# A change to a kernel

A Trainium2 kernel in Tile. Each change is traced through the code before it is run; then its result is given, and at the end why.

## The inputs

From the reference program:

~~~python
D_MODEL = 1024
BATCH = 1
SEQ = 256
DEPTH = 1
CHUNK = 64
N_META = 16
D_MIX = D_MODEL
A_WIDTH = D_MIX // 2
A_HEAD_DIM = 64
A_HEADS = A_WIDTH // (2 * A_HEAD_DIM)
B_WIDTH = D_MIX - A_WIDTH
B_KEY_DIM = 128
B_VAL_DIM = 128
B_HEADS = B_WIDTH // B_VAL_DIM
ROPE_THETA = 10000.0
Q_BLOCK = 128
A_QK = A_HEADS * 2 * A_HEAD_DIM
A_V = A_HEADS * 2 * A_HEAD_DIM
B_QF = B_HEADS * B_KEY_DIM
B_IG = B_HEADS * B_VAL_DIM
IN_SPLITS = (A_QK, A_QK, A_V, B_QF, B_QF, B_IG, B_IG)
D_IN = A_QK * 2 + A_V + B_QF * 2 + B_IG * 2
N_EXPERTS = 32
TOP_K = 4
D_EXPERT = D_MODEL
SWIGLU_ALPHA = 1.702
SWIGLU_LIMIT = 7.0
EXPERT_BLOCK = 256
DEEPNORM_ALPHA = (2 * DEPTH) ** 0.25
DEEPNORM_BETA = (8 * DEPTH) ** -0.25
LN_EPS = 1e-5
RMS_EPS = 1e-5
kernel_name = 'hybrid_diffattn_hgrn2_moe_block'
_drawn_inputs = setup_inputs
def setup_inputs(seed: int = 0) -> dict:
    key = jax.random.key(seed)
    ks = jax.random.split(key, 24)
    f32 = jnp.float32
    nrm = lambda k, s: jax.random.normal(k, s, f32)
    return {
        'x': nrm(ks[0], (BATCH, SEQ, D_MODEL)),
        'meta_tokens': nrm(ks[1], (N_META, D_MODEL)),
        'ln_emb_g': 1.0 + 0.02 * nrm(ks[2], (D_MODEL,)),
        'ln_emb_b': 0.02 * nrm(ks[3], (D_MODEL,)),
        'w_in': nrm(ks[4], (DEPTH, D_MODEL, D_IN)) * D_MODEL ** -0.5,
        'lambda_q1': 0.1 * nrm(ks[5], (DEPTH, A_HEAD_DIM)),
        'lambda_k1': 0.1 * nrm(ks[6], (DEPTH, A_HEAD_DIM)),
        'lambda_q2': 0.1 * nrm(ks[7], (DEPTH, A_HEAD_DIM)),
        'lambda_k2': 0.1 * nrm(ks[8], (DEPTH, A_HEAD_DIM)),
        'subln_g': 1.0 + 0.02 * nrm(ks[9], (DEPTH, 2 * A_HEAD_DIM)),
        'hgrn_lb_table': 0.5 * nrm(ks[10], (DEPTH + 1, B_QF)),
        'hgrn_norm_g': 1.0 + 0.02 * nrm(ks[11], (DEPTH, B_VAL_DIM)),
        'w_out': nrm(ks[12], (DEPTH, D_MIX, D_MODEL)) * (D_MIX ** -0.5) * DEEPNORM_BETA,
        'ln1_g': 1.0 + 0.02 * nrm(ks[13], (DEPTH, D_MODEL)),
        'ln1_b': 0.02 * nrm(ks[14], (DEPTH, D_MODEL)),
        'w_router': nrm(ks[15], (DEPTH, D_MODEL, N_EXPERTS)) * D_MODEL ** -0.5,
        'b_router': 0.01 * nrm(ks[16], (DEPTH, N_EXPERTS)),
        'w_gate_up': nrm(ks[17], (DEPTH, N_EXPERTS, D_MODEL, 2 * D_EXPERT)) * D_MODEL ** -0.5,
        'b_gate_up': 0.01 * nrm(ks[18], (DEPTH, N_EXPERTS, 2 * D_EXPERT)),
        'w_down': nrm(ks[19], (DEPTH, N_EXPERTS, D_EXPERT, D_MODEL)) * (D_EXPERT ** -0.5) * DEEPNORM_BETA,
        'b_down': 0.01 * nrm(ks[20], (DEPTH, N_EXPERTS, D_MODEL)),
        'ln2_g': 1.0 + 0.02 * nrm(ks[21], (DEPTH, D_MODEL)),
        'ln2_b': 0.02 * nrm(ks[22], (DEPTH, D_MODEL)),
    }
def setup_inputs(seed=0):
    import zlib
    import numpy as np
    out = dict(_drawn_inputs(seed))
    spreads = {}
    factors = {'lambda_q1': 8.0,
     'subln_g': 3.368,
     'hgrn_lb_table': 2.848,
     'hgrn_norm_g': 4.573,
     'b_router': 3.047,
     'b_gate_up': 8.0,
     'b_down': 8.0,
     'ln2_g': 2.745,
     'ln2_b': 2.828}
    for name, (base, spread) in spreads.items():
        noise = np.random.default_rng([zlib.crc32(name.encode()), seed]).standard_normal(out[name].shape)
        drawn = base * np.exp(spread * noise) if base else spread * noise
        out[name] = jnp.asarray(drawn.astype(out[name].dtype))
    for name, factor in factors.items():
        out[name] = (out[name] * factor).astype(out[name].dtype)
    return out
~~~

## The kernel

This version passes the check below. Parts that the changes do not touch are left out, as marked.

~~~python
import math
from contextlib import ExitStack
import numpy as np
import concourse.bacc as bacc
import concourse.bass as bass
import concourse.tile as tile
from concourse import mybir
from concourse.bass_utils import run_bass_kernel_spmd
F32 = mybir.dt.float32
F32R = mybir.dt.float32r
I32 = mybir.dt.int32
U32 = mybir.dt.uint32
AF = mybir.ActivationFunctionType
OP = mybir.AluOpType
PSUM = mybir.MemoryType.PSUM if hasattr(mybir, "MemoryType") else bass.MemoryType.PSUM
P = 128
D = 1024
T = 256
NM = 16
L = T + NM
NE = 32
SL = 64
KT = D // P
ALPHA = 2.0 ** 0.25
LAM0 = 0.8 - 0.6 * math.exp(0.0)
EPS = 1e-5
RING, RAW, SPL, T1, T4 = 6, 4, 3, 9, 4
PIECES = ([j for m in range(4) for j in (16 + m, 12 + m)] + [20, 21, 22, 23, 24, 25, 26, 27]
          + [j for m in range(4) for j in (m, 4 + m)] + [8, 9, 10, 11])
HEADS = [4, 5, 6, 7, 0, 1, 2, 3]
C_ID, C_TRI, C_ONE, C_IOTA, C_IOTA1 = 0, 128, 256, 384, 416
C_KC = C_IOTA1 + P
C_KR, C_GRP, C_SEL = C_KC + 2, C_KC + 2 + NE, C_KC + 4 + NE
C_CAP = C_SEL + 2 * 2
NC_CONST = C_CAP + NE
E_ROT, E_COS = 0, 128
E_SIN, E_MSK = E_COS + L, E_COS + 2 * L
NC_MIX = E_MSK + 5 * 64
V_EG, V_EB, V_SUB, V_HN, V_LB, V_LAM, V_G1, V_B1 = 0, 8, 16, 17, 18, 26, 30, 38
NC_VEC, NC_VEC0 = 46, 16
STEPS = """
# ... lines 42 to 73 left out
NS = 2
UNITS = [(64, (0, 1)), (32, (28, 29, 30, 31)), (128, (2,)), (64, (18, 19)), (64, (16, 17)), (64, (14, 15)), (64, (12, 13)),
# ... lines 76 to 114 left out
def build(ctx, tc, x, meta, consts_d, mixc_d, vecs_d, rows_d, win_d, wout_d, wr_d, br_d, bgu_d, bdn_d, wexp_d, out):
    nc = tc.nc
    cpool = ctx.enter_context(tc.tile_pool(name="cpool", bufs=1))
    small = ctx.enter_context(tc.tile_pool(name="small", bufs=2))
    ps = ctx.enter_context(tc.tile_pool(name="ps", bufs=2, space=bass.MemoryType.PSUM))
# ... lines 120 to 122 left out
    wpool = wst.enter_context(tc.tile_pool(name="wpool", bufs=1, side="right"))
    rawst = ExitStack()
    pool = rawst.enter_context(tc.tile_pool(name="pro", bufs=1, side="right"))
    ring = ctx.enter_context(tc.tile_pool(name="ring", bufs=RING))
    def slot(name):
        return ring.tile([P, 4096], F32, name=name, tag="w")
    c4, c1, c2, c3 = (slot("c%d" % i) for i in range(4))
    def bank(tag):
        return ps.tile([P, 512], F32, name="ps_" + tag, tag=tag, bufs=4 if tag == "s" else 2)
    def t1(name, shape=(P, L), dt=F32):
        return cpool.tile(list(shape), dt, name=name, tag="t1", bufs=T1)
    def t4(name, shape=(P, D), dt=F32):
        return cpool.tile(list(shape), dt, name=name, tag="t4", bufs=T4)
    h = cpool.tile([P, 2, D], F32, name="h")
    con = cpool.tile([P, NC_CONST], F32, name="con")
    vec = cpool.tile([P, NC_VEC], F32, name="vec")
    mixc = pool.tile([P, NC_MIX], F32, name="mixc")
# ... lines 140 to 142 left out
    def fetch(i):
        t = pool.tile([P, 1024], F32, name="wraw", tag="raw", bufs=RAW)
        nc.sync.dma_start(t, win_d[i] if i < 28 else wout_d[i - 28])
        wraw[i] = t
    parts = {}
    def split(i):
        raw = wraw.pop(i)
        hi = wpool.tile([P, 1024], F32R, name="whi", tag="hi", bufs=SPL)
        lo = wpool.tile([P, 1024], F32R, name="wlo", tag="lo", bufs=SPL)
        nc.scalar.copy(hi, raw)
        nc.vector.tensor_tensor(lo, raw, hi.bitcast(F32), op=OP.subtract)
        parts[i] = (hi, lo)
        if i + RAW < 36:
            fetch(i + RAW)
    epst = cpool.tile([P, 1], F32, name="epst")
    nc.vector.memset(epst, EPS)
    warm = small.tile([P, 1], F32, name="warm", bufs=1)
# ... lines 160 to 166 left out
    ident = con[:, C_ID:C_ID + P]
    ones = con[:, C_ONE:C_ONE + P]
    for i in range(RAW):
        fetch(i)
    wr = cpool.tile([P, KT, NE], F32, name="wr")
    br = cpool.tile([1, NE], F32, name="br")
    brb = cpool.tile([P, NE], F32, name="brb")
    bgu = cpool.tile([P, 2, 512], F32R, name="bgu")
# ... lines 175 to 177 left out
    def row_bcast(r, name):
        t = pool.tile([P, D], F32, name=name, tag="raw", bufs=RAW)
        nc.sync.dma_start(t, bass.AP(tensor=rows_d.tensor, offset=rows_d.offset + r * D, ap=[[0, P], [1, D]]))
        return t
    def ln_stats(src, n, nm):
        st = small.tile([P, 2, 6], F32, name="st_" + nm, tag="st", bufs=3)
        for c in range(2):
            nc.vector.bn_stats(st[:n, c, :], src[:, c * 512:(c + 1) * 512])
        mv = small.tile([P, 2], F32, name="mv_" + nm, tag="mv", bufs=3)
        nc.vector.bn_aggr(mv[:n], st[:n])
        sd = small.tile([P, 1], F32, name="sd_" + nm, tag="sd", bufs=3)
        nc.scalar.activation(sd[:n], mv[:n, 1:2], AF.Sqrt, bias=epst[:n], scale=1.0)
        rs = small.tile([P, 1], F32, name="rs_" + nm, tag="rs", bufs=3)
        nc.vector.reciprocal(rs[:n], sd[:n])
        return mv[:n, 0:1], rs[:n]
    hH = c1[:, 0:KT * L].bitcast(F32R).rearrange("p (k t) -> p k t", k=KT)
    hL7 = pool.tile([P, L], F32R, name="hL7")
# ... lines 195 to 198 left out
    def keep_busy(dst, n):
        for _ in range(n):
            nc.tensor.matmul(dst, ident, ident, start=True, stop=True)
    keep_busy(tb[7][:, 384:512], 9)
    for src, n, c0, more in ((hm[:, :], NM, 0, 2), (h[:, 0, :], P, NM, 5), (h[:, 1, :], P, NM + P, 4)):
        mu, rs = ln_stats(src, n, "e")
        if c0 > NM:
            nmr = small.tile([P, 1], F32, name="nmr")
# ... lines 207 to 220 left out
    lb = cpool.tile([P, 4], F32, name="lb")
    olb = cpool.tile([P, 4], F32, name="olb")
    nlam = cpool.tile([P, 1], F32, name="nlam")
    sub8 = cpool.tile([P, 1], F32, name="sub8")
    def bounds():
        nc.sync.dma_start(vec[:, NC_VEC0:], vecs_d[:, NC_VEC0:])
        lbd = small.tile([P, 4], F32, name="lbd", bufs=1)
        nc.vector.tensor_tensor(lbd, vec[:, V_LB:V_LB + 4], vec[:, V_LB + 4:V_LB + 8], op=OP.subtract)
        nc.scalar.activation(lb, lbd, AF.Sigmoid)
        nc.vector.tensor_scalar(olb, lb, -1.0, 1.0, op0=OP.mult, op1=OP.add)
        nc.vector.tensor_scalar(sub8, vec[:, V_SUB:V_SUB + 1], 1.0 - LAM0, None, op0=OP.mult)
    def lam():
        lp = small.tile([64, 2], F32, name="lp", bufs=1)
        nc.vector.tensor_tensor(lp, vec[0:64, V_LAM:V_LAM + 2], vec[0:64, V_LAM + 2:V_LAM + 4], op=OP.mult)
        b = bank("g")
        nc.tensor.matmul(b[:, 0:2], ones[0:64, :], lp, start=True, stop=True)
        le = small.tile([P, 2], F32, name="le", bufs=1)
        nc.scalar.activation(le, b[:, 0:2], AF.Exp)
        nc.vector.scalar_tensor_tensor(nlam, le[:, 1:2], -LAM0, le[:, 0:1], op0=OP.add, op1=OP.subtract)
# ... lines 240 to 260 left out
    def residual():
        eg, eb = row_bcast(0, "eg"), row_bcast(1, "eb")
        for a in range(2):
            nc.vector.tensor_tensor(h[:, a, :], h[:, a, :], eg, op=OP.mult)
            nc.vector.tensor_tensor(h[:, a, :], h[:, a, :], eb, op=OP.add)
    rc, rings = [0], []
    def chunk(src, parts=1):
        i = rc[0]
        rc[0] += 1
        j = i if i < RING + 4 else (i - RING - 4) % (RING + 3)
        if i == RING + 1:
            t = cpool.tile([P, 4096], F32, name="wchunk", tag="yacc")
        elif j < RING:
            t = ring.tile([P, 4096], F32, name="wchunk", tag="w")
        else:
            t = rings[0 if j == RING else 1].tile([P, 4096], F32, name="wchunk", tag="w")
        for j in range(parts):
            js = slice(j * 4096 // parts, (j + 1) * 4096 // parts)
            nc.sync.dma_start(t[:, js], src[:, js])
        return t
    def project(i, n, post):
        whi, wlo = parts.pop(i)
        b = bank("pj")
        for k in range(KT):
            ks = slice(k * P, (k + 1) * P)
            for j, (w, v) in enumerate(((whi, hH[:, k]), (whi, hL[k]), (wlo, hH[:, k]))):
                nc.tensor.matmul(b[:, 0:n], w[:, ks], v[:, L - n:L], start=(k == 0 and j == 0),
                                 stop=(k == KT - 1 and j == 2))
        post(b[:, 0:n])
    def both(i):
        bs = []
        for q in range(2):
            bs.append((bank("g" if q else "pj"), parts.pop(i + q)) + posts[i + q])
        for k in range(KT):
            ks = slice(k * P, (k + 1) * P)
            for b, (whi, wlo), n, _ in bs:
                for j, (w, v) in enumerate(((whi, hH[:, k]), (whi, hL[k]), (wlo, hH[:, k]))):
                    nc.tensor.matmul(b[:, 0:n], w[:, ks], v[:, L - n:L], start=(k == 0 and j == 0),
                                     stop=(k == KT - 1 and j == 2))
        for b, _, n, post in bs:
            post(b[:, 0:n])
    def part(c, o, n, rows=P):
        return c[0:rows, o:o + n]
# ... lines 304 to 306 left out
    Tns = [part(c3, 3584, 512), pool.tile([P, 256], F32, name="Tn1")]
    Tmns = [pool.tile([P, 32], F32, name="Tmn%d" % i) for i in range(2)]
    Tm = pool.tile([P, 4, NM], F32, name="Tm")
    Km = pool.tile([P, 4, NM], F32, name="Km")
# ... lines 311 to 313 left out
    vmt = pool.tile([P, 512], F32, name="vm")
# ... lines 315 to 324 left out
    def pad(i):
        if i == 0:
            nc.gpsimd.memset(part(c4, 1024, 1024), 0.0)
            nc.gpsimd.memset(vmt, 0.0)
        else:
            nc.gpsimd.memset(part(c3, 3424, 512), 0.0)
    def take(bufs, key):
        turn[key] = turn.get(key, -1) + 1
        return bufs[turn[key] % len(bufs)]
    yHL = cpool.tile([P, 2, 8, T], F32R, name="yHL", tag="yacc")
    yH, yL = yHL[:, 0], yHL[:, 1]
    def post_f(m):
        def post(b):
            s, s2 = t1("sgf"), t1("sgn")
            nc.scalar.activation(s, b, AF.Sigmoid)
            nc.scalar.activation(s2, b, AF.Sigmoid, scale=-1.0)
            lo, hi = olb[:, m:m + 1], lb[:, m:m + 1]
            nc.vector.tensor_scalar(Tm[:, m, :], s[:, 0:NM], lo, hi, op0=OP.mult, op1=OP.add)
            nc.vector.tensor_scalar(Tx[:, m, :], s[:, NM:L], lo, hi, op0=OP.mult, op1=OP.add)
            nc.vector.tensor_scalar(Km[:, m, :], s2[:, 0:NM], lo, None, op0=OP.mult)
            nc.vector.tensor_scalar(Kx[:, m, :], s2[:, NM:L], lo, None, op0=OP.mult)
        return post
    def post_q(m):
        def post(b):
            s = t1("sgq")
            nc.scalar.activation(s[:, 0:T], b, AF.Sigmoid)
            nc.vector.scalar_tensor_tensor(Qx[:, m, :], b, float(P) ** -0.5, s[:, 0:T], op0=OP.mult, op1=OP.mult)
        return post
    def post_g(m):
        def post(b):
            s = t1("sgg")
            nc.scalar.activation(s[:, 0:T], b, AF.Sigmoid)
            nc.vector.tensor_tensor(sg[:, m, :], b, s[:, 0:T], op=OP.mult)
        return post
    st = {}
    def hg_diag():
        for c in range(2):
            b = bank("s")
            for j in range(4):
                i = c * 4 + j
                nc.tensor.matmul(b[:, j * P:(j + 1) * P], Kx[:, i // 2, (i % 2) * P:(i % 2 + 1) * P],
                                 Qx[:, i // 2, (i % 2) * P:(i % 2 + 1) * P], start=True, stop=True)
            nc.vector.tensor_tensor(ATd.rearrange("p h a t -> p (h a) t")[:, c * 4:(c + 1) * 4, :],
                                    b.rearrange("p (i t) -> p i t", t=P),
                                    ident[:, None, :].to_broadcast([P, 4, P]), op=OP.mult)
        nc.vector.tensor_tensor(Qf, Qf, Tf, op=OP.mult)
        st["T"], st["Tm"] = Tf, Tm.rearrange("p h t -> p (h t)")
# ... lines 372 to 415 left out
    def hg_meta():
        for c in range(2):
            b = bank("s")
            for j in range(2):
                nc.tensor.matmul(b[0:NM, j * T:(j + 1) * T], Km[:, 2 * c + j, :], Qx[:, 2 * c + j, :],
                                 start=True, stop=True)
            nc.scalar.copy(ATm[0:NM, 2 * c:2 * c + 2, :].rearrange("p h t -> p (h t)"), b[0:NM])
    def post_v(nm, m):
        def post(b):
            s = take(vts, "vt")
            nc.scalar.copy(s, b)
            vals[nm, m] = s
        return post
    def v_turn(nm, m):
        vx, vm = vals[nm]
        s = vals.pop((nm, m))
        c = bank("g")
        nc.tensor.transpose(c[0:NM, 0:P], s[:, 0:NM], ident)
        for a in range(2):
            nc.tensor.transpose(c[:, P + a * P:2 * P + a * P], s[:, NM + a * P:NM + (a + 1) * P], ident)
        nc.vector.tensor_copy(vm[0:NM, m * P:(m + 1) * P], c[0:NM, 0:P])
        nc.vector.tensor_copy(vx[:, :, m * P:(m + 1) * P], c[:, P:3 * P].rearrange("p (a t) -> p a t", a=2))
    rp = {}
    def post_r(key, n):
        def post(b):
            s = take(rss, "rs")
            nc.scalar.copy(s[:, 0:n], b)
            rp[key] = s
        return post
    def rope(key, dst, m, n):
        s = rp.pop(key)
        c = bank("g")
        nc.tensor.matmul(c[:, 0:n], mixc[:, E_ROT:E_ROT + P], s[:, 0:n], start=True, stop=True)
        t = t1("rt")
        nc.vector.tensor_tensor(t[:, 0:n], c[:, 0:n], mixc[:, E_SIN + L - n:E_SIN + L], op=OP.mult)
        nc.vector.tensor_tensor(s[:, 0:n], s[:, 0:n], mixc[:, E_COS + L - n:E_COS + L], op=OP.mult)
        nc.vector.tensor_tensor(dst[:, m, :], s[:, 0:n], t[:, 0:n], op=OP.add)
    os = {}
    def square(row, o):
        ss = small.tile([P, 2], F32, name="ss", bufs=3)
        for a in range(2):
            sq = t1("sq")
            nc.scalar.activation(sq[:, 0:P], o[:, a, :], AF.Square, accum_out=ss[:, a:a + 1])
        os[row] = (o, ss)
    def fin(row):
        o, ss = os.pop(row)
        nc.scalar.activation(ss, ss, AF.Sqrt, bias=epst, scale=1.0 / P)
# ... lines 463 to 473 left out
        else:
            nc.scalar.mul(yH[:, row, :], c, sub8)
            nc.vector.scalar_tensor_tensor(yL[:, row, :], c, sub8, yH[:, row, :].bitcast(F32), op0=OP.mult,
                                           op1=OP.subtract)
    aT = {}
    def scores(hh, a):
        nk = NM + P * (a + 1)
        sc = [bank("s")[:, 0:nk] for m in range(2)]
        for m in range(2):
            nc.tensor.matmul(sc[m], qT[m * 64:(m + 1) * 64, hh, a * P:(a + 1) * P],
                             kT[m * 64:(m + 1) * 64, hh, 0:nk], start=True, stop=True)
        mx = small.tile([P, 2], F32, name="mx", bufs=3)
        for m in range(2):
            nc.vector.memset(sc[m][0:64, nk - 64:nk], -1e30)
            nc.vector.tensor_reduce(mx[:, m:m + 1], sc[m], axis=mybir.AxisListType.X, op=OP.max)
        nc.vector.tensor_scalar(mx, mx, -0.125, None, op0=OP.mult)
        p = take(prs, "pr")
        z = small.tile([P, 2], F32, name="z", bufs=3)
        for m in range(2):
            nc.scalar.activation(p[:, m, 0:nk], sc[m], AF.Exp, bias=mx[:, m:m + 1], scale=0.125,
                                 accum_out=z[:, m:m + 1])
        nc.vector.reciprocal(z, z)
        nc.vector.tensor_tensor(z[:, 1:2], z[:, 1:2], nlam, op=OP.mult)
        nc.vector.tensor_scalar(p[:, 1, 0:nk], p[:, 1, 0:nk], z[:, 1:2], None, op0=OP.mult)
        nc.vector.scalar_tensor_tensor(p[:, 0, 0:nk], p[:, 0, 0:nk], z[:, 0:1], p[:, 1, 0:nk],
                                       op0=OP.mult, op1=OP.add)
        aT[hh, a] = p
    def a_turn(hh, a):
        p = aT.pop((hh, a))
        if a == 0:
            aT[hh] = (take(aTms, "aTm"), take(aT0s, "aT0"))
        aTm, aT0 = aT[hh]
        c = bank("g")
        nc.tensor.transpose(c[0:NM, 0:P], p[:, 0, 0:NM], ident)
        for s in range(a + 1):
            nc.tensor.transpose(c[:, (s + 1) * P:(s + 2) * P], p[:, 0, NM + s * P:NM + (s + 1) * P], ident)
        nc.scalar.copy(aTm[0:NM, a * P:(a + 1) * P], c[0:NM, 0:P])
        nc.scalar.copy(aT0[:, a * P:(2 * a + 1) * P], c[:, P:(a + 2) * P])
    def token_major(row, terms):
        o = bank("s")[:, 0:T].rearrange("p (a v) -> p a v", a=2)
        for a in range(2):
            for j, (w, v) in enumerate(terms[a]):
                nc.tensor.matmul(o[:, a, :], w, v, start=(j == 0), stop=(j == len(terms[a]) - 1))
        square(row, o)
    def out_a(hh):
        aTm, aT0 = aT.pop(hh)
        va, vam = vals["a"]
        hs = slice(hh * P, (hh + 1) * P)
        token_major(hh, [[(aTm[:, 0:P], vam[:, hs]), (aT0[:, 0:P], va[:, 0, hs])],
                         [(aTm[:, P:T], vam[:, hs]), (aT0[:, P:T], va[:, 0, hs]), (aT0[:, T:T + P], va[:, 1, hs])]])
    def out_b(hh):
        vb, vbm = vals["b"]
        hs = slice(hh * P, (hh + 1) * P)
        token_major(4 + hh, [[(ATm[:, hh, 0:P], vbm[:, hs]), (ATd[:, hh, 0, :], vb[:, 0, hs])],
                             [(ATm[:, hh, P:T], vbm[:, hs]), (ATx[:, hh, :], vb[:, 0, hs]),
                              (ATd[:, hh, 1, :], vb[:, 1, hs])]])
# ... lines 530 to 538 left out
    def prefetch(n):
        for _ in range(n):
            pre.append(chunk(wexp_d[len(pre)]))
    def begin(a):
        mix.append([bank("s" if a else "pj") for _ in range(2)])
    def mixin(a, n):
        k = HEADS[n]
        whi, wlo = parts[28 + n]
        for c in range(2):
            cs = slice(c * 512, (c + 1) * 512)
            for j in range(3):
                y = (yL if j == 1 else yH)[:, k]
                nc.tensor.matmul(mix[a][c], y[:, a * P:(a + 1) * P], (wlo if j == 2 else whi)[:, cs],
                                 start=(n == 0 and j == 0), stop=(n == KT - 1 and j == 2))
    def close():
        rawst.close()
        rings.append(ctx.enter_context(tc.tile_pool(name="ring2", bufs=1)))
    do = dict(both=both, project=lambda i: project(i, *posts[i]), split=split, prefetch=prefetch, fold=router_fold, residual=residual,
              diagonal=hg_diag, lam=lam, level=hg_level, meta=hg_meta, out_a=out_a, out_b=out_b, norm=fin, scores=scores,
              turn=a_turn, values_a=lambda m: v_turn("a", m), values_b=lambda m: v_turn("b", m), begin=begin, mix=mixin, pad=pad,
              rope_q=lambda m: rope(("q", m), qT, m, T), rope_k=lambda m: rope(("k", m), kT, m, L), close=close)
    bounds()
    split(2)
# ... lines 562 to 565 left out
    rings.append(ctx.enter_context(tc.tile_pool(name="ring3", bufs=2, side="right")))
    prefetch(3)
    msk = cpool.tile([P, 2, NE], F32, name="msk")
    gat = cpool.tile([P, 2, NE], F32, name="gat")
    psm = cpool.tile([P, 2, NE], F32, name="psm")
    hTs, mus = {}, {}
    def total1(a):
        ha = h[:, a, :]
        for c in range(2):
            cs = slice(c * 512, (c + 1) * 512)
            nc.vector.scalar_tensor_tensor(ha[:, cs], ha[:, cs], ALPHA, mix[a][c], op0=OP.mult, op1=OP.add)
        mus[a] = ln_stats(ha, P, "l1")
    def turn1(a):
        hTs[a] = t4("h1T", (P, KT, P))
        for c in range(2):
            b = bank("s")
            for k in range(4):
                nc.tensor.transpose(b[:, k * P:(k + 1) * P], h[:, a, (c * 4 + k) * P:(c * 4 + k + 1) * P], ident)
            (nc.vector.tensor_copy if a and c else nc.scalar.copy)(hTs[a][:, c * 4:c * 4 + 4, :],
                                                                   b.rearrange("p (k t) -> p k t", t=P))
    lg = bank("g").rearrange("p (a q e) -> p a q e", a=2, q=8)
    def logits(a, ks):
        for k in ks:
            nc.tensor.matmul(lg[:, a, 0:4, :], hTs[a][:, k, :], wr[:, k, None, :].to_broadcast([P, 4, NE]),
                             start=(k == 0), stop=(k == KT - 1))
    ls = small.tile([P, 2, NE], F32, name="lgs", bufs=1)
    m8 = small.tile([P, 2, 8], F32, name="m8", bufs=1)
    def choose(a):
        nc.vector.scalar_tensor_tensor(ls[:, a, :], lg[:, a, 0, :], mus[a][1], brb, op0=OP.mult, op1=OP.add)
        i8 = small.tile([P, 8], U32, name="i8")
        nc.vector.max(m8[:, a, :], ls[:, a, :])
        nc.vector.max_index(i8, m8[:, a, :], ls[:, a, :])
        f8 = small.tile([P, 8], F32, name="f8")
        nc.vector.tensor_copy(f8, i8)
        eq = small.tile([P, 4, NE], F32, name="eq", bufs=1)
        nc.vector.tensor_tensor(eq, con[:, None, C_IOTA:C_IOTA + NE].to_broadcast([P, 4, NE]),
                                f8[:, 0:4][:, :, None].to_broadcast([P, 4, NE]), op=OP.is_equal)
        nc.vector.tensor_reduce(msk[:, a, :], eq.rearrange("p j e -> p e j"), axis=mybir.AxisListType.X, op=OP.add)
    cn = bank("g")[:, 0:2 * NE].rearrange("p (a e) -> p a e", a=2)
    def position(a):
        nc.tensor.matmul(cn[:, a, :], con[:, C_TRI:C_TRI + P], msk[:, a, :], start=True, stop=(a == 0))
        if a:
            nc.tensor.matmul(cn[:, a, :], ones, msk[:, 0, :], start=False, stop=True)
        nc.vector.scalar_tensor_tensor(psm[:, a, :], cn[:, a, :], 1.0, msk[:, a, :], op0=OP.add, op1=OP.mult)
    def normal(a):
        mu, rs = mus[a]
        nmr = small.tile([P, 1], F32, name="nmr")
        nc.vector.scalar_tensor_tensor(nmr, mu, -1.0, rs, op0=OP.mult, op1=OP.mult)
        nc.scalar.activation(h[:, a, :], h[:, a, :], AF.Identity, bias=nmr, scale=rs)
    def weigh(a):
        nm = small.tile([P, 1], F32, name="nm")
        nc.vector.tensor_scalar(nm, m8[:, a, 0:1], -1.0, None, op0=OP.mult)
        ex = small.tile([P, NE], F32, name="ex")
        nc.scalar.activation(ex, ls[:, a, :], AF.Exp, bias=nm, scale=1.0)
        e4 = small.tile([P, 4], F32, name="e4")
        zz = small.tile([P, 1], F32, name="zz")
        nc.scalar.activation(e4, m8[:, a, 0:4], AF.Exp, bias=nm, scale=1.0, accum_out=zz)
        nc.vector.reciprocal(zz, zz)
        nc.vector.scalar_tensor_tensor(gat[:, a, :], ex, zz, msk[:, a, :], op0=OP.mult, op1=OP.mult)
    def hot(pc, n, w):
        G = t1("G", (P, 2, n, w))
        nc.vector.tensor_tensor(G, con[:, None, None, C_IOTA1:C_IOTA1 + w].to_broadcast([P, 2, n, w]),
                                pc[:, :, :, None].to_broadcast([P, 2, n, w]), op=OP.is_equal)
        return G
    def hot1(G, pc, n, a):
        w = P // n
        nc.vector.tensor_tensor(G[:, a], con[:, None, C_IOTA1:C_IOTA1 + w].to_broadcast([P, n, w]),
                                pc[:, a, :][:, :, None].to_broadcast([P, n, w]), op=OP.is_equal)
    def gather(G, amid=None):
        XT = t4("XT", (P, KT, P))
        ns = G.shape[2] * G.shape[3]
        bs = [bank("s") for _ in range(2)]
        for a in range(2):
            for k in range(KT):
                if amid and (a, k) == (0, 6):
                    amid()
                nc.tensor.matmul(bs[k // 4][:, k % 4 * P:k % 4 * P + ns], h[:, a, k * P:(k + 1) * P],
                                 G[:, a].rearrange("p n w -> p (n w)"), start=(a == 0 and k % 4 == 0),
                                 stop=(a == 1 and k % 4 == 3))
        for k in range(KT):
            src, gk, bk = bs[k // 4][:, k % 4 * P:k % 4 * P + ns], vec[:, V_G1 + k:V_G1 + k + 1], vec[:, V_B1 + k:V_B1 + k + 1]
            if k >= 4:
                nc.vector.tensor_scalar(XT[:, k, 0:ns], src, gk, bk, op0=OP.mult, op1=OP.add)
            else:
                nc.scalar.activation(XT[:, k, 0:ns], src, AF.Identity, bias=bk, scale=gk)
        return XT
    def gated(G, gc):
        Gg = t1("Gg", G.shape)
        nc.vector.tensor_tensor(Gg, G, gc[:, :, :, None].to_broadcast(G.shape), op=OP.mult)
        return Gg
    def turned(Gg):
        cb = bank("g")
        ns = Gg.shape[2] * Gg.shape[3]
        for a in range(2):
            nc.tensor.transpose(cb[0:ns, a * P:(a + 1) * P], Gg[:, a].rearrange("p n w -> p (n w)"), ident)
        C = t1("C", (P, 2, P))
        nc.vector.tensor_copy(C[0:ns], cb[0:ns, 0:T].rearrange("p (a t) -> p a t", a=2))
        return C[0:ns]
    def swiglu(gu):
        g = t1("g", (P, 256))
        up = t1("up", (P, 256))
        sgm = t1("sgm", (P, 256))
        nc.vector.tensor_scalar(g, gu[:, 0:256], 7.0, None, op0=OP.min)
        nc.scalar.activation(sgm, g, AF.Sigmoid, scale=1.702)
        nc.vector.tensor_scalar(up, gu[:, 256:512], 7.0, -7.0, op0=OP.min, op1=OP.max)
        nc.vector.scalar_tensor_tensor(up, up, 1.0, g, op0=OP.add, op1=OP.mult)
        nc.vector.tensor_tensor(up, up, sgm, op=OP.mult)
        return up
    def act_turn(up):
        tr = bank("g")
        for c in range(2):
            nc.tensor.transpose(tr[:, c * P:(c + 1) * P], up[:, c * P:(c + 1) * P], ident)
        at = t1("at", (P, 2, P))
        nc.vector.tensor_copy(at, tr[:, 0:256].rearrange("p (c s) -> p c s", c=2))
        return at
    def bias_of(src, w):
        t = t1("sel", (P, 256), F32R)
        k = 6 if w == 32 else 2
        src = src[:, 2:4] if k == 2 and src.shape[1] == 6 else src
        nc.gpsimd.tensor_copy(t[:, 0:k * w].rearrange("p (j w) -> p j w", j=k), src.to_broadcast([P, k, w]))
        return t[:, 0:k * w]
    def expert64(X, Y, u, w, sel, amid=()):
        def then(p):
            for q, f in amid:
                if p == q:
                    f()
        def gate_up(pp, half=None):
            gu = bank("pj")
            nc.tensor.matmul(gu, sel, bgu[:, pp], start=True, stop=False)
            for kh in range(2):
                wv = w(pp * 2 + kh).rearrange("p (k c) -> p k c", k=4)
                for k in range(4):
                    for ab in range(2):
                        nc.tensor.matmul(gu[ab * 64:(ab + 1) * 64, :], X[:, kh * 4 + k, u * SL:(u + 1) * SL],
                                         wv[:, k, ab * 512:(ab + 1) * 512], start=False, stop=(kh == 1 and k == 3))
                if half and kh == 0:
                    half()
                then(pp * 2 + kh)
            return swiglu(gu)
        def down(c):
            wv = w(4 + c).rearrange("p (f c) -> p f c", f=KT)
            for f in range(KT):
                if len(aTs) == f // 4:
                    aTs.append(act_turn(ups[1]))
                for ab in range(2):
                    nc.tensor.matmul(dn[c][ab * 64:(ab + 1) * 64, 0:256],
                                     aTs[f // 4][:, f % 2, f // 2 % 2 * 64:f // 2 % 2 * 64 + 64],
                                     wv[:, f, ab * 256:(ab + 1) * 256], start=(f == 0), stop=(f == KT - 1))
                if c == 1 and f == 1:
                    then(6)
            for ab in range(2):
                nc.scalar.copy(
                    Y[u * 64:(u + 1) * 64, c * 512 + ab * 256:c * 512 + (ab + 1) * 256],
                    dn[c][ab * 64:(ab + 1) * 64, 0:256])
        ups = [gate_up(0)]
        aTs = []
        ups.append(gate_up(1, lambda: aTs.append(act_turn(ups[0]))))
        then(4)
        if any(p == 4 for p, _ in amid):
            aTs.append(act_turn(ups[1]))
        dn = [bank("pj") for _ in range(2)]
        down(0)
        then(5)
        down(1)
    def expert128(X, Y, w, sel, amid=()):
        def then(p):
            for q, f in amid:
                if p == q:
                    f()
        def gate_up(pp):
            gus = [bank("s" if pp else "pj") for _ in range(2)]
            for ab in range(2):
                nc.tensor.matmul(gus[ab], sel[:, ab * P:(ab + 1) * P], bgu[:, pp], start=True, stop=False)
            for kh in range(2):
                wv = w(pp * 2 + kh).rearrange("p (k c) -> p k c", k=4)
                for ab in range(2):
                    for k in range(4):
                        nc.tensor.matmul(gus[ab], X[:, kh * 4 + k, :], wv[:, k, ab * 512:(ab + 1) * 512],
                                         start=False, stop=(kh == 1 and k == 3))
                then(pp * 2 + kh)
            return [swiglu(g) for g in gus]
        def down(c):
            wv = w(4 + c).rearrange("p (f c) -> p f c", f=KT)
            for f in range(KT):
                nc.tensor.matmul(dn[c], aT[f // 2][:, f % 2, :], wv[:, f, :], start=(f == 0), stop=(f == KT - 1))
            (nc.vector.tensor_copy if c else nc.scalar.copy)(Y[:, c * 512:(c + 1) * 512], dn[c])
        ups = gate_up(0)
        ups += gate_up(1)
        aT = [act_turn(v) for v in ups[0:2]]
        then(4)
        aT += [act_turn(v) for v in ups[2:4]]
        dn = [bank("pj") for _ in range(2)]
        down(0)
        then(5)
        down(1)
    def expert32(X, Y, u, w, sel, amid=()):
        def then(p):
            for q, f in amid:
                if p == q:
                    f()
        us = slice(u * 32, (u + 1) * 32)
        gu = bank("pj")
        for pp in range(2):
            nc.tensor.matmul(gu, sel[:, 64 - 64 * pp:192 - 64 * pp], bgu[:, pp], start=(pp == 0), stop=False)
        for kh in range(2):
            wv = [w(pp * 2 + kh).rearrange("p (k c) -> p k c", k=4) for pp in range(2)]
            for k in range(4):
                for q in range(4):
                    nc.tensor.matmul(gu[q * 32:(q + 1) * 32, :], X[:, kh * 4 + k, us],
                                     wv[q // 2][:, k, q % 2 * 512:(q % 2 + 1) * 512], start=False,
                                     stop=(kh == 1 and k == 3))
            then(kh * 2)
            then(kh * 2 + 1)
        up = swiglu(gu)
        then(4)
        at = act_turn(up)
        dn = bank("pj")
        wv = [w(4 + c).rearrange("p (f c) -> p f c", f=KT) for c in range(2)]
        for f in range(KT):
            for q in range(4):
                nc.tensor.matmul(dn[q * 32:(q + 1) * 32, 0:256], at[:, f % 2, f // 2 * 32:(f // 2 + 1) * 32],
                                 wv[q // 2][:, f, q % 2 * 256:(q % 2 + 1) * 256], start=(f == 0), stop=(f == KT - 1))
            if f == 3:
                then(5)
        for q in range(4):
            nc.scalar.copy(Y[us, q * 256:(q + 1) * 256], dn[q * 32:(q + 1) * 32, 0:256])
    def spread(q):
        row = late["both"][:, 2 + q, :]
        for c in range(2):
            b = bank("s")
            nc.tensor.matmul(b, ones[0:1, :], row[0:1, c * 512:(c + 1) * 512], start=True, stop=True)
            nc.scalar.copy(row[:, c * 512:(c + 1) * 512], b)
    def combine(C, Y):
        acc = late["both"]
        for a in range(2):
            for c in range(2):
                cs = slice(c * 512, (c + 1) * 512)
                o = bank("s")
                nc.tensor.matmul(o, C[:, a, :], Y[0:C.shape[0], cs], start=True, stop=True)
                nc.vector.tensor_tensor(acc[:, a, cs], acc[:, a, cs], o, op=OP.add)
    def dynamic(e6, parts=1):
        return lambda i: chunk(wexp_d[bass.ds(e6 + i, 1)].rearrange("a p c -> p (a c)"), parts if i > 2 else 1)
    def weights(r, parts=1):
        if r < NS:
            return lambda i: pre[r * 6 + i] if r * 6 + i < len(pre) else chunk(wexp_d[r * 6 + i])
        return dynamic(nc.sync.value_load(ordi[0:1, r:r + 1], min_val=0, max_val=(NE - 1) * 6), parts)
    perm = small.tile([P, NE], F32, name="perm", bufs=1)
    cc = small.tile([P, 1], F32, name="cc", bufs=1)
    ordi = cpool.tile([1, 65], I32, name="ordi")
    sels = cpool.tile([P, 6, NE], F32, name="sels")
    psms = cpool.tile([P, 2, NE], F32, name="psms")
    gats = cpool.tile([P, 2, NE], F32, name="gats")
    def ranks():
        b = bank("g")
        for a in range(2):
            for q in range(4):
                nc.tensor.matmul(b[q * NE:(q + 1) * NE, 0:1], msk[:, a, :], ones[:, 0:1], start=(a == 0), stop=(a == 1))
        for a in range(2):
            nc.tensor.matmul(b[:, NE:2 * NE], ones, msk[:, a, :], start=(a == 0), stop=(a == 1))
        nc.vector.tensor_copy(cc, b[:, 0:1])
        kc = small.tile([P, 1], F32, name="kc", bufs=1)
        nc.vector.scalar_tensor_tensor(kc, cc, float(NE), con[:, C_KC:C_KC + 1], op0=OP.mult, op1=OP.add)
        kr = small.tile([P, NE], F32, name="kr", bufs=1)
        nc.vector.scalar_tensor_tensor(kr, b[:, NE:2 * NE], float(NE), con[:, C_KR:C_KR + NE], op0=OP.mult, op1=OP.add)
        rk = small.tile([P, 1], F32, name="rk", bufs=1)
        nc.vector.tensor_scalar(kr, kr, kc, 0.0, op0=OP.is_gt, op1=OP.add, accum_out=rk)
        nc.vector.tensor_scalar(perm, con[:, C_IOTA:C_IOTA + NE], rk, None, op0=OP.is_equal)
    def places():
        b = bank("g")
        nc.tensor.matmul(b[0:1, 0:NE], con[0:NE, C_KC + 1:C_KC + 2], perm[0:NE, :], start=True, stop=True)
        nc.tensor.matmul(b[0:1, NE:2 * NE], cc[0:NE, :], perm[0:NE, :], start=True, stop=True)
        ordf = small.tile([1, 65], F32, name="ordf", bufs=1)
        nc.vector.tensor_copy(ordf[:, 0:NE], b[0:1, 0:NE])
        nc.vector.tensor_tensor(ordf[:, NE:2 * NE], b[0:1, NE:2 * NE], con[0:1, C_CAP:C_CAP + NE], op=OP.is_gt)
        nc.vector.tensor_reduce(ordf[:, 64:65], ordf[:, NE:2 * NE], axis=mybir.AxisListType.X, op=OP.max)
        nc.vector.tensor_copy(ordi, ordf)
    late = {}
    def gates_turn():
        late["bdn"] = bdn = t4("bdn", (NE + 1, D))
        nc.scalar.dma_start(bdn[0:NE], bdn_d)
        nc.scalar.dma_start(bdn[NE:NE + 1], rows_d[3:4])
        late["gT"] = gT = t1("gT", (NE + 1, T))
        nc.vector.memset(gT[NE:NE + 1], ALPHA)
        for a in range(2):
            gt = bank("g")
            nc.tensor.transpose(gt[0:NE, 0:P], gat[:, a, :], ident)
            nc.scalar.copy(gT[0:NE, a * P:(a + 1) * P], gt[0:NE, 0:P])
    def places_turn():
        late["pT"] = pT = t1("pT", (NE, 2, P))
        for a in range(2):
            b = bank("g")
            nc.tensor.transpose(b[0:NE, 0:P], psm[:, a, :], ident)
            nc.scalar.copy(pT[:, a, :], b[0:NE, 0:P])
    def sort():
        pT, gT = late.pop("pT"), late["gT"]
        for q in range(6):
            nc.vector.tensor_scalar(sels[:, q, :], perm, con[:, C_GRP + q - 2:C_GRP + q - 1] if 2 <= q < 4 else 0.0, None,
                                    op0=OP.mult)
        for a in range(2):
            b = bank("g")
            nc.tensor.matmul(b[:, 0:NE], pT[:, a, :], perm[0:NE, :], start=True, stop=True)
            nc.tensor.matmul(b[:, NE:2 * NE], gT[0:NE, a * P:(a + 1) * P], perm[0:NE, :], start=True, stop=True)
            nc.vector.tensor_copy(psms[:, a, :], b[:, 0:NE])
            nc.vector.tensor_copy(gats[:, a, :], b[:, NE:2 * NE])
    def load_rows():
        late["both"] = acc = cpool.tile([P, 4, D], F32, name="acc", tag="yacc")
        for q in range(2):
            nc.scalar.dma_start(acc[0:1, 2 + q, :], rows_d[4 + q:5 + q, :])
        nc.scalar.dma_start(acc[0:1, 0, :], rows_d[2:3, :])
    def begin_acc():
        acc, bdn, gT = late["both"], late.pop("bdn"), late.pop("gT")
        for c in range(2):
            cs = slice(c * 512, (c + 1) * 512)
            g1 = bank("s")
            nc.tensor.matmul(g1, ones[0:1, :], acc[0:1, 0, cs], start=True, stop=True)
            for a in (1, 0):
                nc.vector.scalar_tensor_tensor(acc[:, a, cs], h[:, a, cs], ALPHA, g1, op0=OP.mult, op1=OP.mult)
        for a in range(2):
            for c in range(2):
                cs = slice(c * 512, (c + 1) * 512)
                b = bank("s")
                nc.tensor.matmul(b, gT[:, a * P:(a + 1) * P], bdn[:, cs], start=True, stop=True)
                nc.vector.tensor_tensor(acc[:, a, cs], acc[:, a, cs], b, op=OP.add)
    total1(0)
    turn1(0)
# ... lines 891 to 899 left out
    G = t1("G", (P, 2, 2, SL))
# ... lines 901 to 904 left out
    XT = gather(G, lambda: (position(1), hot1(G, psm[:, :, 0:2], 2, 1)))
    total, Cs, Ys, Gs = {}, {}, {}, {}
    coming = {0: XT}
    def span(i):
        return slice(UNITS[i][1][0], UNITS[i][1][-1] + 1)
    def one_hots(i):
        Gs[i] = hot(psms[:, :, span(i)], len(UNITS[i][1]), UNITS[i][0])
        coming[i] = gather(Gs[i])
    def slot_gates(i):
        Cs[i] = turned(gated(Gs[i], gats[:, :, span(i)]))
    def weigh_first():
        for a in range(2):
            weigh(a)
        Gs[0] = gated(G, gat[:, :, 0:2])
    def turn_first():
        gates_turn()
        Cs[0] = turned(Gs[0])
    def begin_total():
        for a in range(2):
            total[a] = [bank("s") for _ in range(2)]
            for c in range(2):
                nc.tensor.matmul(total[a][c], ident, late["both"][:, a, c * 512:(c + 1) * 512], start=True, stop=False)
    def add_total(i, c):
        for a in range(2):
            nc.tensor.matmul(total[a][c], Cs[i][:, a, :], Ys[i][:, c * 512:(c + 1) * 512], start=False, stop=(i == end))
    chosen = {}
    def choose_bias(i, r):
        src = con[:, C_SEL:C_SEL + 2 * NS].rearrange("p (j r) -> p j r", j=2) if r < NS else sels
        chosen[r] = bias_of(src[:, :, r:r + 1], UNITS[i][0])
    line = [(i, r) for i, (_, unit) in enumerate(UNITS) for r in unit]
    choose_bias(*line.pop(0))
    end = len(UNITS) - 1
    for i, (w, unit) in enumerate(UNITS):
        XT = coming.pop(i)
        Ys[i] = t4("Y")
        for u, r in enumerate(unit):
            amid = []
            if u == 0 and i and i < end:
                amid.append((4, lambda: combine(Cs.pop(i - 1), Ys.pop(i - 1))))
            if u == 0 and i == end:
                amid += [(c, lambda c=c: add_total(end - 1, c)) for c in range(2)]
            if u and i == end:
                amid.append((6, lambda: add_total(end, 0)))
            if i in (end - 2, end - 1) and u == len(unit) - 1:
                amid.append((3, lambda: spread(i - end + 2)))
            if i == 0:
                amid += [(0, ranks), (0, weigh_first), (1, places), (2, turn_first), (2, places_turn), (3, sort)] if u == 0 else []
            if i == 0 and u == 1:
                amid.append((3, load_rows))
            if i == 1 and u == 0:
                amid.insert(0, (2, begin_acc))
            if u == len(unit) - 1 and i == end - 1:
                amid += [(1, lambda: one_hots(end)), (4, begin_total), (5, lambda: slot_gates(end))]
            elif u == len(unit) - 1 and i < end:
                amid += [(4, lambda: one_hots(i + 1)), (5, lambda: slot_gates(i + 1))]
            sel = chosen.pop(r)
            if line:
                j, q = line.pop(0)
                choose_bias(j, q)
            if w == 32:
                expert32(XT, Ys[i], u, weights(r), sel, amid)
            elif w == 64:
                expert64(XT, Ys[i], u, weights(r, 4 if i == end and u else 1), sel, amid)
            else:
                expert128(XT, Ys[i], weights(r), sel, amid)
    add_total(end, 1)
    ov = out.rearrange("(a p) d -> p a d", p=P)
    acc = late["both"]
    def finish(src):
        g2, b2 = acc[:, 2, :], acc[:, 3, :]
        st = small.tile([P, 2, 2, 6], F32, name="st_l2", bufs=1)
        mv = small.tile([P, 2, 2], F32, name="mv_l2", bufs=1)
        rs = small.tile([P, 2], F32, name="rs_l2", bufs=1)
        nmr = small.tile([P, 2], F32, name="nmr_l2", bufs=1)
        for c in range(2):
            for a in range(2):
                nc.vector.bn_stats(st[:, a, c, :], src(a, c))
                if c:
                    nc.vector.bn_aggr(mv[:, a, :], st[:, a])
                    nc.scalar.activation(rs[:, a:a + 1], mv[:, a, 1:2], AF.Sqrt, bias=epst, scale=1.0)
        res = [t4("res") for _ in range(2)]
        for a in range(2):
            nc.vector.reciprocal(rs[:, a:a + 1], rs[:, a:a + 1])
            nc.vector.scalar_tensor_tensor(nmr[:, a:a + 1], mv[:, a, 0:1], -1.0, rs[:, a:a + 1], op0=OP.mult, op1=OP.mult)
        for a in range(2):
            nc.scalar.activation(res[a][:, 0:512], src(a, 0), AF.Identity, bias=nmr[:, a:a + 1], scale=rs[:, a:a + 1])
        for a in range(2):
            f0, f1 = res[a][:, 0:512], res[a][:, 512:1024]
            nc.vector.scalar_tensor_tensor(f1, src(a, 1), mv[:, a, 0:1], g2[:, 512:1024], op0=OP.subtract, op1=OP.mult)
            nc.vector.scalar_tensor_tensor(f1, f1, rs[:, a:a + 1], b2[:, 512:1024], op0=OP.mult, op1=OP.add)
            eng = nc.vector if a else nc.gpsimd
            eng.tensor_tensor(f0, f0, g2[:, 0:512], op=OP.mult)
            eng.tensor_tensor(f0, f0, b2[:, 0:512], op=OP.add)
            for c, f in ((0, f0), (1, f1)):
                (nc.scalar if c else nc.sync).dma_start(ov[:, a, c * 512:(c + 1) * 512], f)
    finish(lambda a, c: total[a][c])
    for a in range(2):
        for c in range(2):
            nc.scalar.copy(acc[:, a, c * 512:(c + 1) * 512], total[a][c])
    order.close()
    anyv = nc.values_load(ordi[0:1, 64:65], min_val=0, max_val=1)
    with tc.If(anyv > 0):
        with tc.For_i(0, NE, 1) as r:
            ovr = nc.values_load(ordi[0:1, bass.ds(r + NE, 1)], min_val=0, max_val=1)
            with tc.If(ovr > 0):
                pc = small.tile([P, 2, 1], F32, name="pc", bufs=1)
                gc = small.tile([P, 2, 1], F32, name="gc", bufs=1)
                sc = small.tile([P, 6, 1], F32, name="sc", bufs=1)
                nc.vector.tensor_copy(pc, psms[:, :, bass.ds(r, 1)])
                nc.vector.tensor_tensor(gc, pc, con[:, None, bass.ds(r + C_CAP, 1)].to_broadcast([P, 2, 1]), op=OP.is_gt)
                nc.vector.tensor_tensor(gc, gc, gats[:, :, bass.ds(r, 1)], op=OP.mult)
                nc.vector.tensor_copy(sc, sels[:, :, bass.ds(r, 1)])
                e6 = nc.sync.value_load(ordi[0:1, bass.ds(r, 1)], min_val=0, max_val=(NE - 1) * 6)
                for base in (0, P):
                    if base:
                        nc.vector.tensor_scalar(pc, pc, float(-base), None, op0=OP.add)
                    G = hot(pc, 1, P)
                    XT = gather(G)
                    C = turned(gated(G, gc))
                    Y = t4("Y")
                    expert128(XT, Y, dynamic(e6), bias_of(sc, P))
                    combine(C, Y)
        finish(lambda a, c: acc[:, a, c * 512:(c + 1) * 512])
def layouts(i):
    f = lambda a: np.ascontiguousarray(np.asarray(a))
    x = f(i["x"]).reshape(T, D)
    vec = np.zeros((P, NC_VEC), np.float32)
# ... lines 1032 to 1045 left out
    bgu = np.tile(f(i["b_gate_up"])[0].reshape(NE, 2, 2, 256, 2).transpose(2, 0, 1, 4, 3).reshape(64, 2, 512), (2, 1, 1))
# ... lines 1047 to 1054 left out
def kernel(**inputs):
    nc = bacc.Bacc("TRN2", target_bir_lowering=False, num_devices=1)
    arrays, args = {}, []
    for name, a in layouts(inputs).items():
        a = np.ascontiguousarray(a)
        arrays["in_" + name] = a
        args.append(nc.dram_tensor("in_" + name, a.shape, mybir.dt.from_np(a.dtype), kind="ExternalInput").ap())
    out = nc.dram_tensor("out_0", (T, D), F32, kind="ExternalOutput").ap()
    with tile.TileContext(nc) as tc, ExitStack() as ctx:
        build(ctx, tc, *args, out)
    r = run_bass_kernel_spmd(nc, [arrays], core_ids=[0])
    return r.results[0]["out_0"].reshape(1, T, D)
~~~

## The check

Each version is built for the chip and then run in the instruction-level simulator with its race detector on. The run must end, and the outputs must be finite and agree with the reference within bounds. A version can fail by a data race, a semaphore race, a deadlock, NaN or inf, wrong values, a read of memory that it has not written, or a refusal by the build. The simulator fills memory that was never written with NaN and refuses most reads of bytes that still belong to an earlier tile. Tile gives a tile its slot at its first write; tiles of one tag take their slots in the order in which the code first writes them, while other ready work may be reordered; a deadlock over slots is found when the kernel is built.

## Change 1, to the kernel above

~~~diff
--- before.py
+++ after.py
@@ -684,7 +684,7 @@
         src = src[:, 2:4] if k == 2 and src.shape[1] == 6 else src
         nc.gpsimd.tensor_copy(t[:, 0:k * w].rearrange("p (j w) -> p j w", j=k), src.to_broadcast([P, k, w]))
         return t[:, 0:k * w]
-    def expert64(X, Y, u, w, sel, amid=()):
+    def expert64(X, Y, u, w, sel, amid=(), last=False):
         def then(p):
             for q, f in amid:
                 if p == q:
@@ -714,7 +714,7 @@
                 if c == 1 and f == 1:
                     then(6)
             for ab in range(2):
-                nc.scalar.copy(
+                (nc.vector.tensor_copy if last and c and ab else nc.scalar.copy)(
                     Y[u * 64:(u + 1) * 64, c * 512 + ab * 256:c * 512 + (ab + 1) * 256],
                     dn[c][ab * 64:(ab + 1) * 64, 0:256])
         ups = [gate_up(0)]
@@ -804,7 +804,7 @@
                 nc.tensor.matmul(o, C[:, a, :], Y[0:C.shape[0], cs], start=True, stop=True)
                 nc.vector.tensor_tensor(acc[:, a, cs], acc[:, a, cs], o, op=OP.add)
     def dynamic(e6, parts=1):
-        return lambda i: chunk(wexp_d[bass.ds(e6 + i, 1)].rearrange("a p c -> p (a c)"), parts if i > 2 else 1)
+        return lambda i: chunk(wexp_d[bass.ds(e6 + i, 1)].rearrange("a p c -> p (a c)"), parts if i > 2 else min(parts, 2) if i else 1)
     def weights(r, parts=1):
         if r < NS:
             return lambda i: pre[r * 6 + i] if r * 6 + i < len(pre) else chunk(wexp_d[r * 6 + i])
@@ -924,8 +924,8 @@
             total[a] = [bank("s") for _ in range(2)]
             for c in range(2):
                 nc.tensor.matmul(total[a][c], ident, late["both"][:, a, c * 512:(c + 1) * 512], start=True, stop=False)
-    def add_total(i, c):
-        for a in range(2):
+    def add_total(i, c, tiles=(0, 1)):
+        for a in tiles:
             nc.tensor.matmul(total[a][c], Cs[i][:, a, :], Ys[i][:, c * 512:(c + 1) * 512], start=False, stop=(i == end))
     chosen = {}
     def choose_bias(i, r):
@@ -944,7 +944,7 @@
             if u == 0 and i == end:
                 amid += [(c, lambda c=c: add_total(end - 1, c)) for c in range(2)]
             if u and i == end:
-                amid.append((6, lambda: add_total(end, 0)))
+                amid.append((6, lambda: add_total(end, 0, (0,))))
             if i in (end - 2, end - 1) and u == len(unit) - 1:
                 amid.append((3, lambda: spread(i - end + 2)))
             if i == 0:
@@ -964,9 +964,10 @@
             if w == 32:
                 expert32(XT, Ys[i], u, weights(r), sel, amid)
             elif w == 64:
-                expert64(XT, Ys[i], u, weights(r, 4 if i == end and u else 1), sel, amid)
+                expert64(XT, Ys[i], u, weights(r, 4 if i == end and u else 1), sel, amid, i == end and u)
             else:
                 expert128(XT, Ys[i], weights(r), sel, amid)
+    add_total(end, 0, (1,))
     add_total(end, 1)
     ov = out.rearrange("(a p) d -> p a d", p=P)
     acc = late["both"]
@@ -997,13 +998,53 @@
             eng.tensor_tensor(f0, f0, b2[:, 0:512], op=OP.add)
             for c, f in ((0, f0), (1, f1)):
                 (nc.scalar if c else nc.sync).dma_start(ov[:, a, c * 512:(c + 1) * 512], f)
-    finish(lambda a, c: total[a][c])
-    for a in range(2):
-        for c in range(2):
-            nc.scalar.copy(acc[:, a, c * 512:(c + 1) * 512], total[a][c])
+    def finish_first():
+        g2, b2 = acc[:, 2, :], acc[:, 3, :]
+        st = small.tile([P, 2, 2, 6], F32, name="st_l2", bufs=1)
+        mv = small.tile([P, 2, 2], F32, name="mv_l2", bufs=1)
+        rs = small.tile([P, 2], F32, name="rs_l2", bufs=1)
+        res = [t4("res") for _ in range(2)]
+        quarters = [(0, 0), (0, 1), (1, 0)]
+        z = {}
+        for a, c in quarters:
+            z[a, c] = bank("g" if c else "pj")
+            nc.tensor.matmul(z[a, c], ones[0:1, :], b2[0:1, c * 512:(c + 1) * 512], start=True, stop=False)
+        def centred(a, c):
+            cs = slice(c * 512, (c + 1) * 512)
+            nc.vector.scalar_tensor_tensor(res[a][:, cs], total[a][c], mv[:, a, 0:1], g2[:, cs], op0=OP.subtract,
+                                           op1=OP.mult)
+        diag = {}
+        def deviation(a):
+            nc.vector.reciprocal(rs[:, a:a + 1], rs[:, a:a + 1])
+            diag[a] = t1("diag", (P, P))
+            nc.vector.tensor_scalar(diag[a], ident, rs[:, a:a + 1], None, op0=OP.mult)
+        for a in range(2):
+            nc.vector.bn_stats(st[:, a, 0, :], total[a][0])
+        for a in range(2):
+            nc.vector.bn_stats(st[:, a, 1, :], total[a][1])
+            nc.vector.bn_aggr(mv[:, a, :], st[:, a])
+            nc.scalar.activation(rs[:, a:a + 1], mv[:, a, 1:2], AF.Sqrt, bias=epst, scale=1.0)
+            if a == 0:
+                centred(0, 0)
+        deviation(0)
+        centred(0, 1)
+        centred(1, 0)
+        deviation(1)
+        centred(1, 1)
+        for a, c in quarters:
+            cs = slice(c * 512, (c + 1) * 512)
+            nc.tensor.matmul(z[a, c], diag[a], res[a][:, cs], start=False, stop=True)
+            nc.scalar.copy(res[a][:, cs], z[a, c])
+            nc.sync.dma_start(ov[:, a, cs], res[a][:, cs])
+        nc.vector.scalar_tensor_tensor(res[1][:, 512:], res[1][:, 512:], rs[:, 1:2], b2[:, 512:], op0=OP.mult, op1=OP.add)
+        nc.scalar.dma_start(ov[:, 1, 512:], res[1][:, 512:])
+    finish_first()
     order.close()
     anyv = nc.values_load(ordi[0:1, 64:65], min_val=0, max_val=1)
     with tc.If(anyv > 0):
+        for a in range(2):
+            for c in range(2):
+                nc.scalar.copy(acc[:, a, c * 512:(c + 1) * 512], total[a][c])
         with tc.For_i(0, NE, 1) as r:
             ovr = nc.values_load(ordi[0:1, bass.ds(r + NE, 1)], min_val=0, max_val=1)
             with tc.If(ovr > 0):
~~~

### Trace

1. The diff, hunk by hunk.
- `expert64` gains `last`; with `last and c and ab` the copy `dn[1][64:128, 0:256]` to `Y[64:128, 768:1024]` moves from ScalarE to VectorE (tag "pj").
- `dynamic`: chunks 1 and 2 load in `min(parts, 2)` DMAs.
- `add_total` gains `tiles`; `amid` point 6 adds only tile 0; `add_total(end, 0, (1,))` follows the loop.
- `last` is passed as `i == end and u`.
- `finish_first` replaces the first `finish`: PSUM `z` (two "pj", one "g"), `res` (two "t4"), `diag` (two "t1"), `st_l2`, `mv_l2`, `rs_l2`.
- The four copies `total` to `acc` move inside `tc.If(anyv > 0)`.

2. The VectorE copy. For u = 1, c = 1, ScalarE reads `dn[1][0:64]` (quadrants 0, 1) and VectorE reads `dn[1][64:128]` (quadrants 2, 3). Can they collide? The Trainium skill, PSUM page, states that two engines collide on one bank and quadrant, and that different quadrants of one bank ran clean. The destinations are columns 512:768 and 768:1024 of `Y`, disjoint. The operand is one fp32 PSUM input with an SBUF output; for u = 1 input and output both start at partition 64. UNITS is partly left out, so whether the last unit has width 64 is not visible; both cases are legal.

3. `dynamic`. With parts = 4 the lambda parses as `parts if i > 2 else (min(parts, 2) if i else 1)`: i = 0 gives 1, i = 1, 2 give 2, i = 3..5 give 4. For 2 parts `chunk` writes `0:2048` and `2048:4096`, the whole tile. With parts = 1 every i gives 1, so the overflow call `dynamic(e6)` is unchanged. `rc` still advances once per chunk and the slot sequence is the same.

4. The `total` groups. Each `total[a][c]` is its own "s" bank, four of `bufs=4`. `total[0][0]`: `begin_total` (start), `add_total(end - 1, 0)`, then at point 6 `add_total(end, 0, (0,))` with `stop=True`. `total[1][0]`: start, end - 1, then `add_total(end, 0, (1,))` with stop. `total[a][1]`: start, end - 1, `add_total(end, 1)`. Each receives unit `end` once. The moved matmul reads `Ys[end][:, 0:512]`, written by `down(0)` of both experts, and `Cs[end]`, which is never popped.

5. PSUM slots for `z`. Quarters (0,0), (1,0) take "pj", (0,1) takes "g"; both tags have 2 slots. Is a "pj" slot held by something that waits on `z`? The last holders are `dn[0]` and `dn[1]`, released by the copies to `Y`, which depend only on the `down` matmuls written before. The last "g" users are the `tr` tiles of `act_turn`, already evacuated to `at`. `z[0,0]` and `z[1,0]` live together on exactly two slots. The tags total 2 + 2 + 4 = 8 banks, with no new tag.

6. The `z` groups. `matmul(z[a, c], ones[0:1, :], b2[0:1, ...], start=True, stop=False)` has K = 1, M = 128, N = 512 and fills one bank on all 128 partitions. `b2[0:1]` is `acc[0:1, 3, :]`, loaded by `load_rows` from `rows_d[5:6]` and rewritten with the same values by `spread(1)`. The Trainium skill, PSUM page, states that a first matmul clears the bits of its own bank only and sets those it writes, so three open groups in three banks are independent. The second matmul, `start=False`, adds `diag[a].T @ res[a][:, cs]`. With `diag[a][p, q] = ident[p, q] * rs[p, a]`, row q of the product is `rs[q] * res[q]`. Both operands are fp32 in SBUF. The result is `b2 + rs * (total - mean) * g2`, the value `finish` computes.

7. Statistics order. `st[:, a, 0]` is written for both a, then `st[:, 0, 1]`, `bn_aggr` to `mv[:, 0]`, Sqrt to `rs[:, 0]`, `centred(0, 0)`; then the same for a = 1. `deviation(0)` inverts `rs[:, 0:1]` once before `diag[0]`; `deviation(1)` inverts `rs[:, 1:2]` once before `diag[1]` and before the last `scalar_tensor_tensor`. Every `centred(a, c)` follows its `bn_aggr`. Each `centred` has one PSUM tensor input; `mv`, `g2` and `res` start at partition 0. `g2` on all partitions comes from `spread(0)`.

8. `res` and the output. For each quarter the sequence is a VectorE write, a TensorE read, a ScalarE overwrite from `z`, a DMA read, all on one tile region that Tile orders by its access history. Quarter (1,1) goes `centred(1, 1)`, in-place scale and add of `b2[:, 512:]`, then `nc.scalar.dma_start`. The four stores cover `ov[:, 0, 0:512]`, `ov[:, 0, 512:]`, `ov[:, 1, 0:512]`, `ov[:, 1, 512:]` once each.

9. SBUF slots. "t4" has 4 slots. `res[0]` is first written at `centred(0, 0)`, which reads `total[0][0]` and `mv[:, 0]`, hence follows tile 0 of both final adds. `Ys[end - 1]` and the earlier XT have had their last reads by then, so two slots are free or freed by matmuls already written; `Ys[end]` is freed by `add_total(end, 1)`, which needs no `res`. `diag` is 512 bytes per partition in a tag already holding `[P, L]` tiles of 1088 bytes, so nothing grows; of 9 slots only `Cs[end]` and the last expert's tiles are still in use.

10. The moved copies. Does holding `total` into the `If` starve tag "s"? Inside the block the copies come first and are the last reads of `total`; the first new "s" tiles are `bs` in `gather`, written later inside `For_i`. No "s" tile is written between `finish_first` and the copies. The copies write `acc[:, 0:2]`, whose last earlier readers are the `begin_total` matmuls; `combine` and the second `finish` read it after them in the same block. If the branch is skipped nothing reads `acc[:, 0:2]` again. This trace leaves open how a tile last read inside a conditional block is released; `acc`, `psms` and `gats` are likewise written outside and last read inside, and no printed line makes the copies wait on a slot. ScalarE and VectorE no longer share the `total` banks before the `If`, which removes a pairing rather than adding one. What `order.close()` ends is among the lines left out.

11. Shared small tags. `st_l2`, `mv_l2`, `rs_l2` have one slot each; the second `finish` writes them after `finish_first` has read its own for the last time, before the block starts. `nmr_l2` is now written and read only inside the block.

12. Weighing. No step found a fault in values, coverage or operands. The riskiest new access is the read of the four `total` banks inside the `If`, with all "s" slots held across its entry; it closes because `nc.scalar.copy(acc[:, a, c * 512:(c + 1) * 512], total[a][c])` stands ahead of `tc.For_i` and of every new `bank("s")`. A slot deadlock at build is the residual risk, then the open `z` groups, closed by `start=True` on separate banks. The version is expected to pass.

Verdict before the run: it passes the check (chance of passing: 77 in 100).

### Result

The version deadlocked.

~~~text
DeadlockException: Deadlock detected!
Tile ps_s_6785 (needed by I-6739, BassTileLoopBlock from kernel.py::1048) is waiting for a slot of tag 's' of pool 'ps' (bufs=4); all of that tag's slots are held by ps_s_6354, ps_s_6355, ps_s_6358, ps_s_6359.
If the tiles on a line above must be live at the same time, raise bufs= for their tag or give some of them another tag.
  line 1104, in kernel: with tile.TileContext(nc) as tc, ExitStack() as ctx:
~~~

## Trying a fix

The message says that `ps_s_6785`, needed by loop block I-6739, waits for tag 's', whose four slots `ps_s_6354`, `ps_s_6355`, `ps_s_6358` and `ps_s_6359` hold. `begin_total` takes exactly four such banks as `total`, and `gather` asks for new ones inside `tc.For_i`. Change 1 moved the last reads of `total`, the four `nc.scalar.copy` calls, into `tc.If(anyv > 0)`, which is scheduled as one unit. The releases likely follow that whole unit, while the loop nested in it needs the slots: a cycle. Step 10 relied on program order inside the block. A repair must end every use of `total` before the block. Placing the copies between `finish_first()` and `order.close()` does so; a fifth bank would exceed PSUM, since the tags already take 4 + 2 + 2 banks.

~~~diff
--- before.py
+++ after.py
@@ -1040,10 +1040,10 @@
         nc.scalar.dma_start(ov[:, 1, 512:], res[1][:, 512:])
     finish_first()
+    for a in range(2):
+        for c in range(2):
+            nc.scalar.copy(acc[:, a, c * 512:(c + 1) * 512], total[a][c])
     order.close()
     anyv = nc.values_load(ordi[0:1, 64:65], min_val=0, max_val=1)
     with tc.If(anyv > 0):
-        for a in range(2):
-            for c in range(2):
-                nc.scalar.copy(acc[:, a, c * 512:(c + 1) * 512], total[a][c])
         with tc.For_i(0, NE, 1) as r:
             ovr = nc.values_load(ordi[0:1, bass.ds(r + NE, 1)], min_val=0, max_val=1)
~~~

The last uses of all four `total` banks now precede the `If`, as in the passing kernel, so their slots can be released before the loop asks for 's'. No bank or SBUF slot is added, and `finish_first`, its `z` groups and the split DMAs stay. The copies share banks with the VectorE reads again, which Tile serializes. The remaining risk is a second fault that the build refusal hid, in `finish_first` or its slots; none is visible in the printed lines. Chance of passing: 88 in 100.

The patched version passed the check.

The run confirms that the build and simulation pass with the copies ahead of the block; it was not run on a chip. The patch cures the fault and gives up one part of the change: the copies run even when `anyv` is 0. "A repair must end every use of `total` before the block" is too strong: giving the loop's banks another tag could also break the cycle, untested. The change's other hunks passed only together.

## Why change 1 failed

A tile that is taken before a `tc.If` and last read inside it keeps its slot for the whole block, so the block's own tiles of that tag need slots beyond it. The rule comes from the refusal and from the run that passed once the reads stood ahead of the block; that the releases come only after the `If`, because it is scheduled as one unit, is the likely mechanism. Tag "s" had no slot to spare.

Before the change these lines were protected by the place of the copies: they stood before `order.close()`, so no use of `total` reached into the block, and all four slots could be free when the loop asked for them.

On a chip. The build stops while the instructions are being ordered, so no program exists and nothing reaches a chip.

On a chip. The build stops while the instructions are being ordered, so no program exists and nothing reaches a chip.

The trace in hindsight. Step 10 raised the right suspicion and closed it wrongly: "no printed line makes the copies wait on a slot." The copies were not the waiters; the loop's new "s" tiles were. The step took a slot to come free right after the last read in program order, even inside an `If`, having just left that release open. Its comparison with `acc`, `psms` and `gats` does not carry over: the loop in the block takes no new tile in their slots. The printed code showed four live `total` tiles against `bufs=4`, with `gather` needing two more inside the block, a margin of zero. Step 12 repeated the error with "it closes because" and ranked the deadlock as residual. Step 7 says "then the same for a = 1", but `if a == 0:` leaves only `centred(0, 0)` in that loop; `centred(1, 0)` comes after `centred(0, 1)`, which does no harm. Steps 4 to 6, on the `total` and `z` groups and their banks, hold, and the patched version keeps those lines.

To carry over. When a change moves the last read of a tile allocated outside a `tc.If` into that block, count the tile's slot as held for the whole block, and check that the tag's `bufs` still covers the tiles that the block and its loops allocate under the same tag.
